# A change to a kernel

A Trainium2 kernel in Tile. Each change is traced through the code before it is run; then its result is given, and at the end why.

## The inputs

From the reference program:

~~~python
D_MODEL = 1024
BATCH = 1
SEQ = 512
DEPTH = 1
CHUNK = 128
RET_HEADS = 4
RET_DK = 128
RET_DV = 256
RET_QK_W = RET_HEADS * RET_DK
RET_V_W = RET_HEADS * RET_DV
SGU_GROUPS = 4
SGU_W = 1024
SGU_GW = SGU_W // SGU_GROUPS
D_FF = 2816
CONV_W = 3
ROPE_BASE = 10000.0
EPS = 1e-6
IN_SPLITS = (RET_QK_W, RET_QK_W, RET_V_W, RET_V_W, SGU_W, SGU_W, D_MODEL, D_MODEL)
IN_W = sum(IN_SPLITS)
kernel_name = "hybrid_retention_sgu_convffn_block"
_drawn_inputs = setup_inputs
def setup_inputs(seed: int = 0) -> dict:
    key = jax.random.key(seed)
    ks = jax.random.split(key, 20)
    f32 = jnp.float32
    nrm = lambda k, shape, s: jax.random.normal(k, shape, f32) * s
    gamma0 = 1.0 - 2.0 ** (-5.0 - np.arange(RET_HEADS, dtype=np.float32))
    logit0 = jnp.asarray(np.log(gamma0) - np.log1p(-gamma0), f32)
    return {
        "x": nrm(ks[0], (BATCH, SEQ, D_MODEL), 1.0),
        "g_pre_mix": 1.0 + nrm(ks[1], (D_MODEL,), 0.05),
        "w_in": nrm(ks[2], (D_MODEL, IN_W), D_MODEL ** -0.5),
        "ret_decay_logit": logit0[None, :] + nrm(ks[3], (2, RET_HEADS), 0.1),
        "sgu_ln_g": 1.0 + nrm(ks[4], (SGU_W,), 0.05),
        "sgu_ln_b": nrm(ks[5], (SGU_W,), 0.02),
        "w_spatial": nrm(ks[6], (SGU_GROUPS, CHUNK, CHUNK), CHUNK ** -0.5),
        "b_spatial": nrm(ks[7], (SGU_GROUPS, CHUNK), 0.02),
        "w_ret_o": nrm(ks[8], (RET_V_W, D_MODEL), RET_V_W ** -0.5),
        "w_sgu_o": nrm(ks[9], (SGU_W, D_MODEL), SGU_W ** -0.5),
        "w_out": nrm(ks[10], (D_MODEL, D_MODEL), D_MODEL ** -0.5),
        "g_post_mix": 1.0 + nrm(ks[11], (D_MODEL,), 0.05),
        "g_pre_ffn": 1.0 + nrm(ks[12], (D_MODEL,), 0.05),
        "w_up": nrm(ks[13], (D_MODEL, 2 * D_FF), D_MODEL ** -0.5),
        "conv_w": nrm(ks[14], (CONV_W, 2 * D_FF), CONV_W ** -0.5),
        "conv_b": nrm(ks[15], (2 * D_FF,), 0.02),
        "w_down": nrm(ks[16], (D_FF, D_MODEL), D_FF ** -0.5),
        "g_post_ffn": 1.0 + nrm(ks[17], (D_MODEL,), 0.05),
    }
def setup_inputs(seed=0):
    import zlib
    import numpy as np
    out = dict(_drawn_inputs(seed))
    spreads = {}
    factors = {'sgu_ln_b': 4.193, 'b_spatial': 4.633, 'conv_b': 3.396}
    for name, (base, spread) in spreads.items():
        noise = np.random.default_rng([zlib.crc32(name.encode()), seed]).standard_normal(out[name].shape)
        drawn = base * np.exp(spread * noise) if base else spread * noise
        out[name] = __import__('jax').numpy.asarray(drawn.astype(out[name].dtype))
    for name, factor in factors.items():
        out[name] = (out[name] * factor).astype(out[name].dtype)
    return out
~~~

## The kernel

This version passes the check below. Parts that the changes do not touch are left out, as marked.

~~~python
from contextlib import ExitStack
import numpy as np
import concourse.bass as bass
import concourse.tile as tile
from concourse import mybir
from concourse.masks import make_identity
from concourse._compat import with_exitstack
F32 = mybir.dt.float32
F32R = mybir.dt.float32r
AF = mybir.ActivationFunctionType
ALU = mybir.AluOpType
P = 128
D = 1024
S = 512
NT = S // P
KD = D // P
DFF = 2816
NF = DFF // P
H = 4
DK = 128
DV = 256
EPS = 1e-6
NW = 146
U0, GATE0, GATE1 = 32, 40, 72
LOOK = 4
NBLK = 76
WARM = 18
RES_OUT = 6
DOWN0 = NW - NF
DP = 9
WHOLE = NF - 2 * DP
EAGER = 7
PRE, FFNG, LNG, LNB = 0, 8, 16, 24
CW, CB = 32, 32 + 3 * 2 * NF
NPAR = CB + 2 * NF
@with_exitstack
def tile_block(ctx: ExitStack, tc, xT, x, wall, par, cs, decay, wsp, bsp, gpost, gffn, out):
    nc = tc.nc
    sb = ctx.enter_context(tc.tile_pool(name="sb", bufs=1))
    pp = ctx.enter_context(tc.tile_pool(name="pp", bufs=8, space=bass.MemoryType.PSUM))
    dp_ = ctx.enter_context(tc.tile_pool(name="dp", bufs=1, space=bass.MemoryType.DRAM))
    uid = [0]
    def nm(s):
        uid[0] += 1
        return f"{s}_{uid[0]}"
    def blk(dt=F32, n="blk", shape=(P, S)):
        return sb.tile(list(shape), dt, tag="blk", bufs=NBLK, name=nm(n))
    def tmp(n="tmp", shape=(P, S)):
        return sb.tile(list(shape), F32, tag="tmp", bufs=6, name=nm(n))
    def halves(n):
        return [blk(n=n), blk(n=n)]
    def small(n, w, bufs=2):
        return sb.tile([P, w], F32, tag=n, bufs=bufs, name=nm(n))
    def ps(shape=(P, S)):
        return pp.tile(list(shape), F32, tag="ps", name=nm("ps"))
    def const(n, shape):
        return sb.tile(list(shape), F32, tag=n, bufs=1, name=n)
    def copy(o, i):
        nc.scalar.activation(out=o, in_=i, func=AF.Copy)
    def as32(t):
        return t.bitcast(F32)
    def split(hi, lo, src):
        copy(hi, src)
        nc.vector.tensor_sub(lo, src, as32(hi))
    RES1 = NW - 22 - 44
    RES0 = RES1 - RES_OUT
    units = []
    i = 0
    while i < NW:
        pair = [(f, i) for f in ("B11", "B21", "T1", "T2", "T3", "T4", "B22")]
        if U0 <= i < GATE0:
            units += pair
            i += 2
        elif GATE0 <= i < GATE1:
            units += pair[:4] + [("blk", i + 2)] + pair[4:] + [("blk", i + 3)]
            i += 4
        elif i == DOWN0:
            for _ in range(2):
                pairs = [[("q", i + j), ("t", i + j)] for j in range(DP)]
                whole = [[("blk", i + DP)], [("blk", i + DP + 1)]]
                for u in pairs[:4] + whole[:1] + pairs[4:6] + whole[1:] + pairs[6:] if i == DOWN0 else pairs + whole:
                    units += u
                i += DP + WHOLE // 2
        else:
            units.append(("blk", i))
            i += 1
    w_ready, w_pos, w_held, w_raw = {}, [0, 0], [0], {}
    def raw_tile():
        return sb.tile([P, 1024], F32, tag="raw", bufs=4, name=nm("raw"))
    def slot(n, at=0, w=1024):
        return sb.tile([P, 1088], F32R, tag="w4", bufs=9, name=nm(n))[:, at : at + w]
    def w_block(i):
        raw = raw_tile() if i else raw0
        resident = RES0 <= i < RES1
        if i > 0:
            nc.sync.dma_start(raw, wall[i])
        if resident:
            hi, lo = [], []
            for c in range(2):
                h_, l_ = blk(F32R, "wh"), blk(F32R, "wl")
                split(h_, l_, raw[:, c * S : (c + 1) * S])
                hi.append(h_)
                lo.append(l_)
        else:
            at = 48 if i >= DOWN0 else 0
            hi, lo = slot("wh", at), slot("wl", at)
            if i == 0:
                pieces = [slice(0, P), slice(P, S), slice(S, 2 * S)]
                for f in pieces:
                    if f.start:
                        nc.sync.dma_start(raw[:, f], wall[i, :, f])
                    (nc.vector.tensor_copy if f.start == 0 else copy)(hi[:, f], raw[:, f])
                for f in pieces:
                    nc.vector.tensor_sub(lo[:, f], raw[:, f], as32(hi[:, f]))
            else:
                split(hi, lo, raw)
        return hi, lo
    def w_form(form, i):
        if form == "B11":
            a, b = raw_tile(), raw_tile()
            nc.sync.dma_start(a, wall[i])
            nc.sync.dma_start(b, wall[i + 1])
            w_raw["B11"], w_raw["B12"] = a[:, :S], a[:, S:]
            w_raw["B22"], w_raw["B21"] = b[:, :S], b[:, S:]
        elif form == "T1":
            t = raw_tile()
            w_raw["T1"], w_raw["T2"], w_raw["T3"], w_raw["T4"] = t[:, :S], t[:, S:], w_raw["B12"], t[:, S:]
            nc.vector.tensor_add(w_raw["T1"], w_raw["B11"], w_raw["B12"])
            nc.vector.tensor_add(w_raw["T3"], w_raw["B12"], w_raw["B22"])
            nc.gpsimd.tensor_tensor(out=w_raw["T2"], in0=w_raw["T1"], in1=w_raw["B22"], op=ALU.add)
        elif form == "T4":
            nc.gpsimd.tensor_tensor(out=w_raw["T4"], in0=w_raw["T2"], in1=w_raw["B21"], op=ALU.add)
        w = slot("wf", 16)
        split(w[:, :S], w[:, S:], w_raw[form])
        return w[:, :S], w[:, S:]
    def w_down(form, i):
        if form == "q":
            raw = w_raw["q"] = raw_tile()
            nc.sync.dma_start(raw, wall[i])
            raw = raw[:, : 3 * 256]
        else:
            b, raw = w_raw["q"], raw_tile()
            two = "p (n c) -> p n c"
            nc.vector.tensor_tensor(
                out=raw[:, :512].rearrange(two, n=2), in0=b[:, :512].rearrange(two, n=2),
                in1=b[:, None, 768:].to_broadcast([P, 2, 256]), op=ALU.add,
            )
            nc.vector.tensor_add(raw[:, 512:768], raw[:, :256], b[:, 256:512])
            nc.vector.tensor_add(raw[:, 768:], raw[:, 512:768], b[:, 512:768])
        w = 768 if form == "q" else 1024
        hi, lo = slot("dh", 48, w), slot("dl", 48, w)
        split(hi, lo, raw)
        return hi, lo
    def w_unit(u):
        return w_block(u[1]) if u[0] == "blk" else w_down(*u) if u[0] in "qt" else w_form(*u)
    def w_size(u):
        return 2 if u[0] in ("blk", "q", "t") else 1
    def w_get(look=LOOK):
        i = w_pos[0]
        w_pos[0] += 1
        room = 2 * look + (2 if w_size(units[i]) == 2 else 0)
        n = sum(w_size(u) for u in units[i : w_pos[1]])
        while w_pos[1] < len(units) and (w_pos[1] <= i or n + w_size(units[w_pos[1]]) <= max(room, 9 if look == LOOK else 0)):
            u = units[w_pos[1]]
            w_ready[w_pos[1]] = w_unit(u)
            w_pos[1] += 1
            n += w_size(u)
        return w_ready.pop(i)
    def mm3(o, ah, al, bh, bl, start, stop):
        nc.tensor.matmul(o, ah, bh, start=start, stop=False)
        nc.tensor.matmul(o, ah, bl, start=False, stop=False)
        nc.tensor.matmul(o, al, bh, start=False, stop=stop)
    part = const("part", [P, NPAR])
    nc.scalar.dma_start(part, par)
    raw0 = raw_tile()
    nc.scalar.dma_start(raw0[:, 0:P], wall[0, :, 0:P])
    wact = const("wact", [P, 16])
    warm = blk(n="warm", shape=(P, P))
    nc.vector.memset(warm, 0.0)
    w16 = warm.bitcast(mybir.dt.bfloat16)
    copy(wact, warm[:, 0:16])
    def col(i):
        return part[:, i : i + 1]
    xh, xl, xg = [], [], {}
    def load_x(k):
        t = tmp("xT")
        nc.sync.dma_start(t, xT[k])
        h_, l_ = blk(F32R, "xh"), blk(F32R, "xl")
        nc.scalar.activation(out=h_, in_=t, func=AF.Copy, scale=col(PRE + k))
        xh.append(h_)
        xl.append(l_)
        return t
    def x_low(k, t):
        nc.vector.scalar_tensor_tensor(
            out=xl[k], in0=t, scalar=col(PRE + k), in1=as32(xh[k]), op0=ALU.mult, op1=ALU.subtract
        )
    def x_scaled(k, t):
        xg[k] = blk(n="xg")
        nc.scalar.activation(out=xg[k], in_=t, func=AF.Copy, scale=col(PRE + k))
    hold = raw_tile()
    nc.vector.memset(hold[:, 0:16], 0.0)
    qk = [ps() for _ in range(8)]
    for _ in range(WARM):
        nc.tensor.matmul(qk[7][:, 0 : 2 * P], w16[:, 0:P], w16, start=True, stop=True)
    xts = []
    for k in range(KD):
        xt = load_x(k)
        xts.append(xt)
        if k:
            x_low(k, xt)
        if k == 2:
            copy(hold[:, 0:16], as32(xl[1])[:, 0:16])
        wh, wl = w_get(1 if k < 4 else LOOK)
        if k == 0:
            x_low(k, xt)
            for a, b in ((wh, xh), (wl, xh), (wh, xl)):
                for m in range(8):
                    nc.tensor.matmul(
                        qk[m], a[:, m * P : (m + 1) * P], b[0], start=a is wh and b is xh, stop=False
                    )
            continue
        if k > 1 and (k - 2) % 4 < 2:
            x_scaled(k - 2, xts[k - 2])
        for m in range(8):
            c = slice(m * P, (m + 1) * P)
            mm3(qk[m], wh[:, c], wl[:, c], xh[k], xl[k], False, k == KD - 1)
    T0, T1 = slice(0, 256), slice(256, 512)
    forms = {n: [] for n in ("S1", "S2", "S3", "S4")}
    def x_forms(k):
        a, b = xg[k], xg[k + 4]
        s_ = blk(n="xs")
        nc.vector.tensor_sub(s_[:, T0], a[:, T1], b[:, T1])
        nc.vector.tensor_sub(s_[:, T1], s_[:, T0], a[:, T0])
        nc.vector.tensor_sub(a[:, T0], a[:, T0], a[:, T1])
        nc.vector.tensor_add(a[:, T1], b[:, T0], s_[:, T1])
        for names, s_ in (("S1", "S2"), s_), (("S3", "S4"), a):
            h_, l_ = blk(F32R, "sh"), blk(F32R, "sl")
            split(h_, l_, s_)
            for n, t in zip(names, (T0, T1)):
                forms[n].append((h_[:, t], l_[:, t]))
    ident = const("ident", [P, P])
    make_identity(nc, ident)
    ones = const("ones", [P, P])
    nc.gpsimd.memset(ones, 1.0)
    wst = blk(n="wst")
    nhalf = const("nhalf", [P, 16])
    nc.gpsimd.memset(nhalf, -0.5)
    def rsqrt(o, v, scale, w):
        t = small("rs", 16, 4)
        nc.gpsimd.tensor_scalar(
            out=t[:, :w], in0=v, scalar1=scale, scalar2=EPS, op0=ALU.mult, op1=ALU.add
        )
        nc.gpsimd.tensor_tensor(out=o, in0=t[:, :w], in1=nhalf[:, :w], op=ALU.pow)
    ss = const("ss", [P, 16])
    for t in range(NT):
        for n in range(2):
            xt = blk(n="x0")
            nc.sync.dma_start(xt, x[t, :, n * S : (n + 1) * S])
            nc.scalar.activation(
                out=xt, in_=xt, func=AF.Square, accum_out=ss[:, 4 * n + t : 4 * n + t + 1]
            )
    nc.vector.tensor_add(ss[:, :NT], ss[:, :NT], ss[:, NT : 2 * NT])
    rstd = const("rstd", [P, NT])
    rsqrt(rstd, ss[:, :NT], 1.0 / D, NT)
    for k in range(2):
        x_forms(k)
    lgt = const("lgt", [P, 8])
    nc.gpsimd.dma_start(lgt, decay.rearrange("a h -> (a h)")[None, :].to_broadcast([P, 8]))
    la, lb, lc, lg = (const(n, [P, 8]) for n in ("la", "lb", "lc", "lg"))
    v = nc.vector
    v.tensor_scalar(out=la, in0=lgt, scalar1=-1.0, scalar2=None, op0=ALU.mult)
    v.tensor_tensor(out=la, in0=la, in1=lgt, op=ALU.min)
    nc.scalar.activation(out=la, in_=la, func=AF.Exp)
# ... lines 274 to 288 left out
    raw = []
# ... lines 290 to 305 left out
    rbc = blk(n="rbc")
# ... lines 307 to 312 left out
    v.tensor_mul(sinr, sinr, rbc)
    def iota(o, pattern, base, mult):
        nc.gpsimd.iota(
            o, pattern=pattern, base=base, channel_multiplier=mult,
            allow_small_or_imprecise_dtypes=True,
        )
    (dp, dn), (xp, xn) = halves("dd"), halves("xx")
    def clip(o, i, op):
        v.tensor_scalar(out=o, in0=i, scalar1=0.0, scalar2=None, op0=op)
# ... lines 322 to 337 left out
    def powers(o, p, n, h):
        v.tensor_scalar(out=o, in0=p, scalar1=lg[:, h : h + 1], scalar2=None, op0=ALU.mult)
        v.scalar_tensor_tensor(
            out=o, in0=n, scalar=lg[:, 4 + h : 5 + h], in1=o, op0=ALU.mult, op1=ALU.add
        )
        nc.scalar.activation(out=o, in_=o, func=AF.Exp)
        return o
    def rotary(m):
        a, b = blk(n="rot"), tmp("rb")
        v.tensor_mul(a, raw[m], cosr)
        v.tensor_mul(b[0:64], raw[m][64:128], sinr[64:128])
        v.tensor_mul(b[64:128], raw[m][0:64], sinr[0:64])
        v.tensor_add(a, a, b)
        return a
    def parts(src, n):
        h_, l_ = blk(F32R, n), blk(F32R, n)
        split(h_, l_, src)
        return h_, l_
    hd = {}
    def prep(h):
        k = rotary(4 + h)
        kp = parts(k, "k")
        q = rotary(h)
        qp = parts(q, "q")
        xi = powers(tmp("xi"), xp, xn, h)
        v.tensor_mul(q, q, xi)
        hd[h] = [qp, kp, parts(q, "qx"), k]
    def k_rows(h):
        k = hd[h][3]
        p = ps()
        for t in range(NT):
            nc.tensor.transpose(p[:, t * P : (t + 1) * P], k[:, t * P : (t + 1) * P], ident)
        kt = tmp("kt")
        v.tensor_mul(
            kt.rearrange("p (t d) -> p t d", t=NT),
            p.rearrange("p (t d) -> p t d", t=NT),
            zt[:, h, :, None].to_broadcast([P, NT, P]),
        )
        hd[h][3] = parts(kt, "kz")
# ... lines 377 to 390 left out
    def v_evac(acc, nh):
        for t in range(NT):
            h_, l_ = blk(F32R, "vh"), blk(F32R, "vl")
            nc.scalar.activation(out=h_, in_=acc[t], func=AF.Copy, scale=rstd[:, t : t + 1])
            v.scalar_tensor_tensor(
                out=l_, in0=acc[t], scalar=rstd[:, t : t + 1], in1=as32(h_),
                op0=ALU.mult, op1=ALU.subtract,
            )
            vh[t, nh], vl[t, nh] = h_, l_
# ... lines 400 to 422 left out
    def states(h):
        nh, e = h // 2, slice((h % 2) * DV, (h % 2 + 1) * DV)
        kh, kl = hd[h][3]
        s = ps()
        for d in range(2):
            for i in range(2):
                t = 2 * d + i
                c = slice(t * P, (t + 1) * P)
                mm3(s[:, d * DV : (d + 1) * DV], kh[:, c], kl[:, c], vh[t, nh][:, e], vl[t, nh][:, e],
                    i == 0, i == 1)
        return parts(s, "st")
# ... lines 434 to 469 left out
    def sv_evac(acc, nh):
        for t in range(NT):
            z = blk(n="sv")
            nc.scalar.activation(
                out=z, in_=acc[t], func=AF.Gelu_apprx_tanh, scale=rstd[:, t : t + 1]
            )
            v.bn_stats(out=sst[:, t, nh, :], in_=z)
            svz[t, nh] = z
        if nh == 1:
            for t in range(NT):
                v.bn_aggr(out=smv[:, t, :], in_=sst[:, t].rearrange("p a b -> p (a b)"))
            rsqrt(srstd, smv[:, :, 1], 1.0, NT)
    def sv_norm():
        for t in range(NT):
            for q in range(2):
                z = svz[t, q]
                v.tensor_scalar(
                    out=z, in0=z, scalar1=smv[:, t, 0:1], scalar2=srstd[:, t : t + 1],
                    op0=ALU.subtract, op1=ALU.mult,
                )
    ogh, ogl = [], []
    def transposed(src, hi, lo):
        for f in range(4):
            p = ps()
            for t in range(NT):
                nc.tensor.transpose(p[:, t * P : (t + 1) * P], src[t][:, f * P : (f + 1) * P], ident)
            h_, l_ = blk(F32R, "gh"), blk(F32R, "gl")
            split(h_, l_, p)
            hi.append(h_)
            lo.append(l_)
    def g_evac(acc, nh):
        for t in range(NT):
            g = tmp("g")
            nc.scalar.activation(out=g, in_=acc[t], func=AF.Silu, scale=rstd[:, t : t + 1])
            v.tensor_mul(o_sb[t, nh], o_sb[t, nh], g)
        transposed([o_sb[t, nh] for t in range(NT)], ogh, ogl)
    for h in range(H):
# ... lines 507 to 515 left out
        for _ in gen:
            pass
        (v_evac, sv_evac, sv_evac, g_evac)[h](acc, (1, 0, 1, 0)[h])
    for n, acc in enumerate(t_group()):
        if n < 2:
            for k in (n + 2, n + 6):
                t = tmp("xT")
                nc.gpsimd.dma_start(t, xT[k])
                x_scaled(k, t)
            x_forms(n + 2)
    sv_norm()
    g_evac(acc, 1)
    def f_block(ah, al, n, between=None):
        wh, wl = w_get()
        o = ps()
        for k in range(n):
            if between and k == n // 2:
                between()
            c = slice(k * P, (k + 1) * P)
            mm3(o, wh[:, c], wl[:, c], ah[k], al[k], k == 0, k == n - 1)
        return o
    class Pair:
        def __init__(self, func, alloc):
            self.func, self.t = func, [alloc(), alloc()]
            self.b = [ps() for _ in range(3)]
        def product(self, b, act, first, w=None):
            wh, wl = w or w_get()
            o = self.b[b][:, T0]
            for k in range(4):
                c = slice(k * P, (k + 1) * P)
                h_, l_ = act(k)
                for n, (w_, a_) in enumerate(((wh, h_), (wh, l_), (wl, h_))):
                    nc.tensor.matmul(
                        o, w_[:, c], a_, start=first and k == n == 0, stop=k == 3 and n == 2,
                        skip_group_check=True,
                    )
            return o
        @staticmethod
        def x(first, t):
            return lambda k: (xh[first + k][:, t], xl[first + k][:, t])
        @staticmethod
        def s(n):
            return lambda k: forms[n][k]
        def part1(self):
            c0, c1 = self.t
            o = self.product(0, self.x(0, T0), True)
            copy(c0[:, T0], o)
            o = self.product(1, self.x(4, T0), True)
            v.tensor_add(c0[:, T0], o, c0[:, T0])
            self.product(2, self.s("S1"), True)
            o = self.product(0, self.s("S2"), False)
            copy(c1[:, T0], o)
            v.tensor_mul(c0[:, T0], c0[:, T0], rbc[:, T0])
        def part2(self):
            c0, c1 = self.t
            o = self.product(0, self.s("S3"), False)
            copy(c1[:, T1], o)
            v.tensor_sub(c1[:, T1], self.b[2][:, T0], c1[:, T1])
            self.w = w_get(), w_get()
        def part3(self):
            c0, c1 = self.t
            o = self.product(0, self.x(4, T1), False, self.w[0])
            v.tensor_mul(c0[:, T1], o, rbc[:, T1])
            nc.scalar.activation(out=c0, in_=c0, func=self.func)
            o = self.product(2, self.s("S4"), False, self.w[1])
            v.tensor_sub(c1[:, T0], o, c1[:, T0])
            v.tensor_mul(c1, c1, rbc)
            nc.scalar.activation(out=c1, in_=c1, func=self.func)
    nc.sync.dma_start(wst, wsp)
    bst = blk(n="bst")
    nc.gpsimd.dma_start(bst, bsp.rearrange("g p -> (g p)")[None, :].to_broadcast([P, S]))
    rw = ps()
    nc.tensor.matmul(rw, ones, wst, start=True, stop=True)
    rws = blk(n="rws")
    copy(rws, rw)
    uT, late = [], None
    for j in range(KD // 2):
        p = Pair(AF.Gelu_apprx_tanh, lambda: blk(n="u"))
        p.part1()
        if late:
            late.part3()
        p.part2()
        late = p
        uT += p.t
    yh, yl = [], []
    def mix(j):
        gs = slice((j // 2) * P, (j // 2 + 1) * P)
        add = tmp("add", (P, P))
        v.scalar_tensor_tensor(
            out=add, in0=rws[:, gs], scalar=col(LNB + j), in1=bst[:, gs],
            op0=ALU.mult, op1=ALU.add,
        )
        o = ps()
        for t in range(NT):
# ... lines 610 to 615 left out
            )
        m = tmp("mix")
        v.scalar_tensor_tensor(
            out=m.rearrange("p (t q) -> p t q", t=NT),
            in0=o.rearrange("p (t q) -> p t q", t=NT),
            scalar=col(LNG + j),
            in1=add[:, None, :].to_broadcast([P, NT, P]),
            op0=ALU.mult,
            op1=ALU.add,
        )
        v.tensor_mul(uT[j], m, uT[j])
        h_, l_ = blk(F32R, "yh"), blk(F32R, "yl")
        split(h_, l_, uT[j])
        yh.append(h_)
        yl.append(l_)
    def gated_pair(ah, al, late=None):
        p = Pair(AF.Sigmoid, lambda: tmp("sig"))
        p.part1()
        if late:
            late.part3()
        o = [f_block(ah, al, KD)]
        p.part2()
        o.append(f_block(ah, al, KD, p.part3))
        return zip(o, p.t)
    r = []
    for j in range(KD // 2):
        for o, t in gated_pair(ogh, ogl, late if j == 0 else None):
            b = blk(n="r")
            v.tensor_mul(b, o, t)
            r.append(b)
        mix(2 * j)
        mix(2 * j + 1)
    mh, ml = [], []
    for j in range(KD // 2):
        for i, (o, t) in enumerate(gated_pair(yh, yl)):
            v.tensor_mul(t, o, t)
            nc.gpsimd.tensor_tensor(out=t, in0=t, in1=r[2 * j + i], op=ALU.add)
            h_, l_ = blk(F32R, "mh"), blk(F32R, "ml")
            split(h_, l_, t)
            mh.append(h_)
            ml.append(l_)
    def bcast(src, n):
        t = halves(n)
        for i in range(2):
            nc.gpsimd.dma_start(t[i], src[None, i * S : (i + 1) * S].to_broadcast([P, S]))
        return t
    class Down:
        def __init__(self, ah, al, nk, res):
            self.a, self.nk, self.res = (ah, al), nk, res
            self.acc = [[ps(), ps()] for _ in range(NT)]
            for k in range(nk - res):
                wh, wl = w_get()
                for t in range(NT):
                    for n in range(2):
                        f = slice(n * S, (n + 1) * S)
                        self.mms(t, k, n, wh[:, f], wl[:, f])
            self.held = [w_get() for _ in range(res)]
        def mms(self, t, k, n, bh, bl):
            c = slice(t * P, (t + 1) * P)
            ah, al = self.a[0][k][:, c], self.a[1][k][:, c]
            o = self.acc[t][n]
            nc.tensor.matmul(o, ah, bh, start=k == 0, stop=False)
            nc.tensor.matmul(o, ah, bl, start=False, stop=False)
            nc.tensor.matmul(o, al, bh, start=False, stop=k == self.nk - 1)
        def finish(self, t, n):
            for i, (wh, wl) in enumerate(self.held):
                self.mms(t, self.nk - self.res + i, n, wh[n], wl[n])
            return self.acc[t][n]
    def mean_square(q, i, p):
        j = tmp("junk")
        nc.scalar.activation(out=j, in_=p, func=AF.Square, scale=D ** -0.5, accum_out=q[:, i : i + 1])
    def row_scale(q):
        s_, o = small("qs", 1, 4), small("qr", 1, 4)
        v.scalar_tensor_tensor(
            out=s_, in0=q[:, 0:1], scalar=EPS, in1=q[:, 1:2], op0=ALU.add, op1=ALU.add
        )
        nc.gpsimd.tensor_tensor(out=o, in0=s_, in1=nhalf[:, 0:1], op=ALU.pow)
        return o
    gpm = bcast(gpost, "gpm")
    h2h, h2l = [], []
    x1 = [[dp_.tile([P, S], F32, tag=f"x1_{t}{n}", name=f"x1_{t}{n}") for n in range(2)] for t in range(NT)]
    for k in range(KD):
        h2h.append(blk(F32R, "h2h"))
        h2l.append(blk(F32R, "h2l"))
    def norms(t, acc):
        xt = halves("x1")
        for n in range(2):
            nc.sync.dma_start(xt[n], x[t, :, n * S : (n + 1) * S])
        q = small("q", 2, 4)
        for n in range(2):
            mean_square(q, n, acc[n])
        sc = row_scale(q)
        q = small("q", 2, 4)
        for n in range(2):
            z = tmp("z")
            v.scalar_tensor_tensor(
                out=z, in0=acc[n], scalar=sc, in1=gpm[n], op0=ALU.mult, op1=ALU.mult
            )
            v.tensor_add(xt[n], xt[n], z)
            mean_square(q, n, xt[n])
            nc.gpsimd.dma_start(x1[t][n], xt[n])
        sc = row_scale(q)
        zs = []
        for n in range(2):
            z = tmp("xn")
            v.tensor_scalar(
                out=z, in0=xt[n], scalar1=sc, scalar2=None, op0=ALU.mult
            )
            zs.append(z)
        return zs
    def turn(t, zs):
        c = slice(t * P, (t + 1) * P)
        for n in range(2):
            p = ps()
            for f in range(4):
                nc.tensor.transpose(p[:, f * P : (f + 1) * P], zs[n][:, f * P : (f + 1) * P], ident)
            for f in range(4):
                k = 4 * n + f
                pf = p[:, f * P : (f + 1) * P]
                nc.scalar.activation(
                    out=h2h[k][:, c], in_=pf, func=AF.Copy, scale=col(FFNG + k)
                )
                v.scalar_tensor_tensor(
                    out=h2l[k][:, c], in0=pf, scalar=col(FFNG + k), in1=as32(h2h[k][:, c]),
                    op0=ALU.mult, op1=ALU.subtract,
                )
    EARLY = 4
    early_w, early_o = [], []
    def early(e, q):
        if q == 0:
            early_w.append(w_get(1))
            early_o.append(ps())
        wh, wl = early_w[e]
        f = slice(q * 256, (q + 1) * 256)
        for k in range(KD):
            c = slice(k * P, (k + 1) * P)
            mm3(early_o[e][:, f], wh[:, c], wl[:, c], h2h[k][:, f], h2l[k][:, f], k == 0, k == KD - 1)
    dn_ = Down(mh, ml, KD, RES_OUT)
    zs = {}
    for t in range(NT):
        acc = [dn_.finish(t, 0)]
        if t > 1:
            turn(t - 2, zs[t - 2])
        acc.append(dn_.finish(t, 1))
        zs[t] = norms(t, acc)
    early(0, 0)
    turn(2, zs[2])
    for e in range(1, EARLY):
        early(e, 0)
    turn(3, zs[3])
    for e in range(EARLY):
        early(e, 1)
    gp, dforms = [], []
    def conv(o, m):
        c = tmp("cv")
        nc.scalar.activation(
            out=c, in_=o, func=AF.Identity, scale=col(CW + 3 * m + 1), bias=col(CB + m)
        )
        v.scalar_tensor_tensor(
            out=c[:, 1:S], in0=o[:, 0 : S - 1], scalar=col(CW + 3 * m), in1=c[:, 1:S],
            op0=ALU.mult, op1=ALU.add,
        )
        v.scalar_tensor_tensor(
            out=c[:, 0 : S - 1], in0=o[:, 1:S], scalar=col(CW + 3 * m + 2), in1=c[:, 0 : S - 1],
            op0=ALU.mult, op1=ALU.add,
        )
        return c
    def gated(ca, cb):
        nc.scalar.activation(out=ca, in_=ca, func=AF.Gelu_apprx_tanh)
        gp.append(blk(n="gp"))
        v.tensor_mul(gp[-1], ca, cb)
    def two_parts(t):
        h_, l_ = blk(F32R, "fh"), blk(F32R, "fl")
        split(h_, l_, t)
        return h_, l_
    def down_forms(j):
        a, b = gp[2 * j], gp[2 * j + 1]
        first = blk(F32R, "fa")
        split(first[:, T0], first[:, T1], a[:, T0])
        s_ = blk(n="fs")
        v.tensor_sub(s_[:, T0], a[:, T1], b[:, T1])
        v.tensor_sub(s_[:, T1], s_[:, T0], a[:, T0])
        v.tensor_sub(a[:, T0], a[:, T0], a[:, T1])
        v.tensor_add(a[:, T1], b[:, T0], s_[:, T1])
        bh, bl = two_parts(b)
        sh, sl = two_parts(s_)
        th, tl = two_parts(a)
        dforms.append({
            "A11": (first[:, T0], first[:, T1]), "A12": (bh[:, T0], bl[:, T0]), "A22": (bh[:, T1], bl[:, T1]),
            "S1": (sh[:, T0], sl[:, T0]), "S2": (sh[:, T1], sl[:, T1]),
            "S3": (th[:, T0], tl[:, T0]), "S4": (th[:, T1], tl[:, T1]),
        })
    for i in range(NF):
        cc = []
        for s_ in range(2):
            e = 2 * i + s_
            o = early_o[e] if e < EARLY else f_block(h2h, h2l, KD)
            cc.append(conv(o, e))
        gated(*cc)
        if i % 2 and i // 2 < EAGER:
            down_forms(i // 2)
    UNITS = (("q", 0, "A11"), ("q", 2, "A12"), ("q", 1, "S4"), ("t", 0, "S1"), ("t", 2, "S2"), ("t", 1, "S3"), ("t", 3, "A22"))
    M1, M2, M3, M5, M6, M7, M4, M8 = range(8)
    whole = []
    def products(m, j, steps={}):
        for n, (unit, at, act) in enumerate(UNITS):
            if n in (0, 3):
                wh, wl = w_get()
            if j == 0:
                m[n] = ps()
            f = slice(at * 256, (at + 1) * 256)
            ah, al = dforms[j][act]
            for t in range(2):
                c = slice(t * P, (t + 1) * P)
                o = m[n][:, t * 256 : (t + 1) * 256]
                for i, (a_, w_) in enumerate(((ah, wh), (ah, wl), (al, wh))):
                    nc.tensor.matmul(
                        o, a_[:, c], w_[:, f], start=j == t == i == 0,
                        stop=j == DP - 1 and i == 2 and n not in (M2, M3, M4), skip_group_check=True,
                    )
            steps.get(n, lambda: None)()
    def add_whole(m, t, g, w, last=False):
        wh, wl = w
        c = slice(t * P, (t + 1) * P)
        for n, b in enumerate(((M2, M3), (M4, M8))[t // 2]):
            o = m[b][:, (t % 2) * 256 : (t % 2 + 1) * 256]
            for k in range(2):
                f = slice(k * S + n * 256, k * S + (n + 1) * 256)
                ah, al = whole[2 * g + k]
                for i, (a_, w_) in enumerate(((ah, wh), (ah, wl), (al, wh))):
                    nc.tensor.matmul(
                        o, a_[:, c], w_[:, f], start=b == M8 and t == 2 and g == k == i == 0,
                        stop=last and k == 1 and i == 2, skip_group_check=True,
                    )
    m = {}
    m[M8] = ps()
    late = list(range(EAGER, DP))
    c11, c12, c21, c22 = c4 = [blk(n="c") for _ in range(4)]
    e1, e3, uu, yy = tmp("e1"), tmp("e3"), tmp("uu"), tmp("yy")
    def after6():
        v.tensor_add(uu, m[M6], e1)
        v.tensor_sub(c12, m[M5], uu)
        v.tensor_add(c12, c12, e3)
    def after7():
        v.tensor_add(e1, m[M7], uu)
        v.tensor_sub(yy, m[M5], e1)
        v.tensor_add(c22, c22, yy)
# ... lines 863 to 884 left out
    def first_share(t):
        zg.append(blk(n="zg"))
        for i in range(2):
            src = c4[2 * (t // 2) + i][:, (t % 2) * 256 : (t % 2 + 1) * 256]
            j = tmp("junk")
            nc.scalar.activation(out=j[:, :256], in_=src, func=AF.Square, scale=D ** -0.5, accum_out=qn[t][:, 2 + i : 3 + i])
            v.tensor_mul(zg[t][:, i * 256 : (i + 1) * 256], src, gpf[0][:, i * 256 : (i + 1) * 256])
        v.tensor_add(qn[t][:, 0:1], qn[t][:, 2:3], qn[t][:, 3:4])
    m = {}
    e1, uu, xx, yy = tmp("e1"), tmp("uu"), tmp("xx"), tmp("yy")
    def after6():
        v.tensor_add(uu, m[M6], e1)
        v.tensor_sub(xx, m[M5], uu)
    def after7():
        v.tensor_add(uu, m[M7], uu)
        v.tensor_sub(yy, m[M5], uu)
    steps = {M1: lambda: copy(e1, m[M1]), M6: after6, M7: after7}
    for j in range(DP):
        products(m, j, steps if j == DP - 1 else {})
        if 1 < j < 2 + NT:
            first_share(j - 2)
    ww = [w_get(), w_get()]
    m[M8] = ps()
    for t in range(NT):
        xt = halves("x1")
        for n in range(2):
            nc.sync.dma_start(xt[n], x1[t][n])
        for g in range(2):
            add_whole(m, t, g, ww[g], g == 1)
        z, zs_ = tmp("z"), tmp("zs")
        for i, (b, e) in enumerate((((M2, e1), (M3, xx)), ((M4, uu), (M8, yy)))[t // 2]):
            f = slice((t % 2) * 256, (t % 2 + 1) * 256)
            v.tensor_add(z[:, i * 256 : (i + 1) * 256], m[b][:, f], e[:, f])
        mean_square(qn[t], 1, z)
        v.tensor_mul(zs_, z, gpf[1])
        sc = row_scale(qn[t])
        zt = (zg[t], zs_)
        for i, (a, b) in enumerate(((0, 512), (512, 768), (768, 1024)) if t == NT - 1 else ((0, 512), (512, 1024))):
            f = slice(a % S, a % S + b - a)
            o = zt[a // S][:, f]
            v.scalar_tensor_tensor(
                out=o, in0=o, scalar=sc, in1=xt[a // S][:, f], op0=ALU.mult, op1=ALU.add
            )
            (nc.sync, nc.scalar)[i % 2].dma_start(out[t, :, a:b], o)
def _parts(a, n, w):
    k = a.shape[0] // P
    return a.reshape(k, P, n, w).transpose(2, 1, 0, 3).reshape(n, P, k * w)
def _rows(a):
    return a.reshape(a.shape[0] // P, P, a.shape[1])
def _pairs(a):
    return a.reshape(4, 2, P, S).transpose(0, 2, 1, 3).reshape(4, P, 2 * S)
def _inter(a, b):
    return np.stack([a, b], 1).reshape(2 * a.shape[0], *a.shape[1:])
def _two(a):
    b = _parts(a, 8, P).reshape(4, 2, P, 2, S)
    return np.stack([
        np.concatenate([b[:, 0, :, 0], b[:, 1, :, 0]], -1), np.concatenate([b[:, 1, :, 1], b[:, 0, :, 1]], -1),
    ], 1)
def _gates(a, w):
    return np.concatenate([_two(a), _parts(w, 8, P).reshape(4, 2, P, 1024)], 1).reshape(16, P, 1024)
def _quads(a):
    b = a.reshape(DP, 2, P, 2, 256)
    return np.concatenate([b[:, 0, :, 0], b[:, 1, :, 1], b[:, 1, :, 0], b[:, 0, :, 1]], -1)
def _down(a):
    r = 2 * DP * P
    return np.concatenate([
        p for n in range(2) for c in [a[:, n * S : (n + 1) * S]]
        for p in (_quads(c[:r]), c[r:].reshape(WHOLE // 2, 2, P, S).transpose(0, 2, 1, 3).reshape(-1, P, 1024))
    ])
def _cols(a):
    return np.ascontiguousarray(a.reshape(-1, P).T)
def _rope():
    half = DK // 2
    inv = (1.0 / (np.float32(10000.0) ** (np.arange(half, dtype=np.float32) / np.float32(half)))).astype(np.float32)
    ang = (np.arange(S, dtype=np.float32)[None, :] * inv[:, None]).astype(np.float32).astype(np.float64)
    c, s = np.cos(ang), np.sin(ang)
    return np.stack([np.concatenate([c, c]), np.concatenate([s, -s])]).astype(np.float32)
def kernel(**inputs):
    import concourse.bacc as bacc
    from concourse.bass_utils import run_bass_kernel_spmd
    i = {k: np.asarray(v_) for k, v_ in inputs.items()}
    x = i["x"][0]
    w = i["w_in"]
    q, k, vv, g, u, sv, ar, asg = np.split(w, [512, 1024, 2048, 3072, 4096, 5120, 6144], axis=1)
    up = i["w_up"]
    wall = np.concatenate([
        _rows(np.concatenate([q, k], 1)),
        _pairs(vv[:, :S]), _pairs(vv[:, S:]),
        _pairs(sv[:, :S]), _pairs(sv[:, S:]),
        _pairs(g[:, :S]), _pairs(g[:, S:]),
        _two(u).reshape(8, P, 1024),
        _gates(ar, i["w_ret_o"]),
        _gates(asg, i["w_sgu_o"]),
        _rows(i["w_out"]),
        _inter(_parts(up[:, :DFF], NF, P), _parts(up[:, DFF:], NF, P)),
        _down(i["w_down"]),
    ])
    assert wall.shape == (NW, P, 1024)
    cw = i["conv_w"].reshape(3, 2, NF, P).transpose(3, 2, 1, 0).reshape(P, -1)
    cb = i["conv_b"].reshape(2, NF, P).transpose(2, 1, 0).reshape(P, -1)
    par = np.concatenate([
        _cols(i["g_pre_mix"]), _cols(i["g_pre_ffn"]), _cols(i["sgu_ln_g"]), _cols(i["sgu_ln_b"]), cw, cb,
    ], 1)
    arrays = {
        "xT": x.T.reshape(KD, P, S),
        "x": x.reshape(NT, P, D),
        "wall": wall,
        "par": par,
        "cs": _rope(),
        "decay": i["ret_decay_logit"],
        "wsp": i["w_spatial"].transpose(2, 0, 1).reshape(P, S),
        "bsp": i["b_spatial"],
        "gpost": i["g_post_mix"],
        "gffn": i["g_post_ffn"],
    }
    arrays = {n: np.ascontiguousarray(a) for n, a in arrays.items()}
    nc = bacc.Bacc("TRN2", target_bir_lowering=False, num_devices=1, dynamic_dma_scratch_size=2048)
    args = [
        nc.dram_tensor(n, a.shape, mybir.dt.from_np(a.dtype), kind="ExternalInput").ap()
        for n, a in arrays.items()
    ]
    o = nc.dram_tensor("out", (NT, P, D), F32, kind="ExternalOutput").ap()
    with tile.TileContext(nc) as tc:
        tile_block(tc, *args, o)
    r = run_bass_kernel_spmd(nc, [arrays], core_ids=[0])
    return r.results[0]["out"].reshape(1, S, D)
~~~

## The check

Each version is built for the chip and then run in the instruction-level simulator with its race detector on. The run must end, and the outputs must be finite and agree with the reference within bounds. A version can fail by a data race, a semaphore race, a deadlock, NaN or inf, wrong values, a read of memory that it has not written, or a refusal by the build. The simulator fills memory that was never written with NaN and refuses most reads of bytes that still belong to an earlier tile. Tile gives a tile its slot at its first write; tiles of one tag take their slots in the order in which the code first writes them, while other ready work may be reordered; a deadlock over slots is found when the kernel is built.

## Change 1, to the kernel above

~~~diff
--- before.py
+++ after.py
@@ -30,6 +30,8 @@
 DP = 9
 WHOLE = NF - 2 * DP
 EAGER = 7
+UP0 = DOWN0 - 2 * NF
+COUPLES = [(i, i + 1) for i in range(3, 21, 2)]
 PRE, FFNG, LNG, LNB = 0, 8, 16, 24
 CW, CB = 32, 32 + 3 * 2 * NF
 NPAR = CB + 2 * NF
@@ -64,16 +66,22 @@
         nc.vector.tensor_sub(lo, src, as32(hi))
     RES1 = NW - 22 - 44
     RES0 = RES1 - RES_OUT
+    FORMS = ("B11", "B21", "T1", "T2", "T3", "T4", "B22")
     units = []
     i = 0
     while i < NW:
-        pair = [(f, i) for f in ("B11", "B21", "T1", "T2", "T3", "T4", "B22")]
+        pair = [(f, i) for f in FORMS]
         if U0 <= i < GATE0:
             units += pair
             i += 2
         elif GATE0 <= i < GATE1:
             units += pair[:4] + [("blk", i + 2)] + pair[4:] + [("blk", i + 3)]
             i += 4
+        elif i == UP0 + 2 * COUPLES[0][0]:
+            for a, b in COUPLES:
+                pair = [(f, UP0 + 2 * a) for f in FORMS]
+                units += pair[:4] + [("sum", UP0 + 2 * b)] + pair[4:] + [("sum", UP0 + 2 * b + 1)]
+            i = UP0 + 2 * COUPLES[-1][1] + 2
         elif i == DOWN0:
             for _ in range(2):
                 pairs = [[("q", i + j), ("t", i + j)] for j in range(DP)]
@@ -151,10 +159,20 @@
         hi, lo = slot("dh", 48, w), slot("dl", 48, w)
         split(hi, lo, raw)
         return hi, lo
+    def w_sum(i):
+        raw = raw_tile()
+        nc.sync.dma_start(raw, wall[i])
+        hi, lo = slot("wh"), slot("wl")
+        copy(hi, raw)
+        nc.scalar.activation(out=lo, in_=raw, func=AF.Copy, scale=-1.0)
+        nc.gpsimd.dma_start(as32(lo), wall[i], accum_op=ALU.add)
+        return hi, lo
     def w_unit(u):
-        return w_block(u[1]) if u[0] == "blk" else w_down(*u) if u[0] in "qt" else w_form(*u)
+        if u[0] in ("blk", "sum"):
+            return (w_block if u[0] == "blk" else w_sum)(u[1])
+        return (w_down if u[0] in "qt" else w_form)(*u)
     def w_size(u):
-        return 2 if u[0] in ("blk", "q", "t") else 1
+        return 2 if u[0] in ("blk", "sum", "q", "t") else 1
     def w_get(look=LOOK):
         i = w_pos[0]
         w_pos[0] += 1
@@ -226,8 +244,8 @@
             mm3(qk[m], wh[:, c], wl[:, c], xh[k], xl[k], False, k == KD - 1)
     T0, T1 = slice(0, 256), slice(256, 512)
     forms = {n: [] for n in ("S1", "S2", "S3", "S4")}
-    def x_forms(k):
-        a, b = xg[k], xg[k + 4]
+    def x_forms(k, a=None, b=None, forms=forms):
+        a, b = a or xg[k], b or xg[k + 4]
         s_ = blk(n="xs")
         nc.vector.tensor_sub(s_[:, T0], a[:, T1], b[:, T1])
         nc.vector.tensor_sub(s_[:, T1], s_[:, T0], a[:, T0])
@@ -535,8 +553,9 @@
             mm3(o, wh[:, c], wl[:, c], ah[k], al[k], k == 0, k == n - 1)
         return o
     class Pair:
-        def __init__(self, func, alloc):
-            self.func, self.t = func, [alloc(), alloc()]
+        def __init__(self, func, alloc, a=None, scale=None):
+            self.func, self.t, self.scale = func, [alloc(), alloc()], scale
+            self.h, self.l, self.forms = a or (xh, xl, forms)
             self.b = [ps() for _ in range(3)]
         def product(self, b, act, first, w=None):
             wh, wl = w or w_get()
@@ -550,12 +569,10 @@
                         skip_group_check=True,
                     )
             return o
-        @staticmethod
-        def x(first, t):
-            return lambda k: (xh[first + k][:, t], xl[first + k][:, t])
-        @staticmethod
-        def s(n):
-            return lambda k: forms[n][k]
+        def x(self, first, t):
+            return lambda k: (self.h[first + k][:, t], self.l[first + k][:, t])
+        def s(self, n):
+            return lambda k: self.forms[n][k]
         def part1(self):
             c0, c1 = self.t
             o = self.product(0, self.x(0, T0), True)
@@ -565,7 +582,8 @@
             self.product(2, self.s("S1"), True)
             o = self.product(0, self.s("S2"), False)
             copy(c1[:, T0], o)
-            v.tensor_mul(c0[:, T0], c0[:, T0], rbc[:, T0])
+            if self.scale is not None:
+                v.tensor_mul(c0[:, T0], c0[:, T0], self.scale[:, T0])
         def part2(self):
             c0, c1 = self.t
             o = self.product(0, self.s("S3"), False)
@@ -575,12 +593,16 @@
         def part3(self):
             c0, c1 = self.t
             o = self.product(0, self.x(4, T1), False, self.w[0])
-            v.tensor_mul(c0[:, T1], o, rbc[:, T1])
-            nc.scalar.activation(out=c0, in_=c0, func=self.func)
+            if self.scale is None:
+                copy(c0[:, T1], o)
+            else:
+                v.tensor_mul(c0[:, T1], o, self.scale[:, T1])
+                nc.scalar.activation(out=c0, in_=c0, func=self.func)
             o = self.product(2, self.s("S4"), False, self.w[1])
             v.tensor_sub(c1[:, T0], o, c1[:, T0])
-            v.tensor_mul(c1, c1, rbc)
-            nc.scalar.activation(out=c1, in_=c1, func=self.func)
+            if self.scale is not None:
+                v.tensor_mul(c1, c1, self.scale)
+                nc.scalar.activation(out=c1, in_=c1, func=self.func)
     nc.sync.dma_start(wst, wsp)
     bst = blk(n="bst")
     nc.gpsimd.dma_start(bst, bsp.rearrange("g p -> (g p)")[None, :].to_broadcast([P, S]))
@@ -590,7 +612,7 @@
     copy(rws, rw)
     uT, late = [], None
     for j in range(KD // 2):
-        p = Pair(AF.Gelu_apprx_tanh, lambda: blk(n="u"))
+        p = Pair(AF.Gelu_apprx_tanh, lambda: blk(n="u"), None, rbc)
         p.part1()
         if late:
             late.part3()
@@ -629,7 +651,7 @@
         yh.append(h_)
         yl.append(l_)
     def gated_pair(ah, al, late=None):
-        p = Pair(AF.Sigmoid, lambda: tmp("sig"))
+        p = Pair(AF.Sigmoid, lambda: tmp("sig"), None, rbc)
         p.part1()
         if late:
             late.part3()
@@ -692,11 +714,13 @@
         nc.gpsimd.tensor_tensor(out=o, in0=s_, in1=nhalf[:, 0:1], op=ALU.pow)
         return o
     gpm = bcast(gpost, "gpm")
-    h2h, h2l = [], []
+    h2h, h2l, h2 = [], [], []
+    h2forms = {n: [] for n in ("S1", "S2", "S3", "S4")}
     x1 = [[dp_.tile([P, S], F32, tag=f"x1_{t}{n}", name=f"x1_{t}{n}") for n in range(2)] for t in range(NT)]
     for k in range(KD):
         h2h.append(blk(F32R, "h2h"))
         h2l.append(blk(F32R, "h2l"))
+        h2.append(blk(n="h2"))
     def norms(t, acc):
         xt = halves("x1")
         for n in range(2):
@@ -731,14 +755,12 @@
                 nc.tensor.transpose(p[:, f * P : (f + 1) * P], zs[n][:, f * P : (f + 1) * P], ident)
             for f in range(4):
                 k = 4 * n + f
-                pf = p[:, f * P : (f + 1) * P]
                 nc.scalar.activation(
-                    out=h2h[k][:, c], in_=pf, func=AF.Copy, scale=col(FFNG + k)
+                    out=h2[k][:, c], in_=p[:, f * P : (f + 1) * P], func=AF.Copy, scale=col(FFNG + k)
                 )
-                v.scalar_tensor_tensor(
-                    out=h2l[k][:, c], in0=pf, scalar=col(FFNG + k), in1=as32(h2h[k][:, c]),
-                    op0=ALU.mult, op1=ALU.subtract,
-                )
+                if t % 2:
+                    d = slice((t - 1) * P, (t + 1) * P)
+                    split(h2h[k][:, d], h2l[k][:, d], h2[k][:, d])
     EARLY = 4
     early_w, early_o = [], []
     def early(e, q):
@@ -805,15 +827,30 @@
             "S1": (sh[:, T0], sl[:, T0]), "S2": (sh[:, T1], sl[:, T1]),
             "S3": (th[:, T0], tl[:, T0]), "S4": (th[:, T1], tl[:, T1]),
         })
-    for i in range(NF):
-        cc = []
-        for s_ in range(2):
-            e = 2 * i + s_
-            o = early_o[e] if e < EARLY else f_block(h2h, h2l, KD)
-            cc.append(conv(o, e))
-        gated(*cc)
+    def tile_done(i, o):
+        gated(*(conv(t, 2 * i + s_) for s_, t in enumerate(o)))
         if i % 2 and i // 2 < EAGER:
             down_forms(i // 2)
+    for k in range(4):
+        x_forms(k, h2[k], h2[k + 4], h2forms)
+    couples = dict(COUPLES)
+    i = 0
+    while i < NF:
+        if i in couples:
+            p = Pair(None, lambda: tmp("c"), (h2h, h2l, h2forms))
+            p.part1()
+            o = [f_block(h2h, h2l, KD)]
+            p.part2()
+            o.append(f_block(h2h, h2l, KD, p.part3))
+            tile_done(i, p.t)
+            tile_done(i + 1, o)
+            i += 2
+        else:
+            o = []
+            for e in (2 * i, 2 * i + 1):
+                o.append(early_o[e] if e < EARLY else f_block(h2h, h2l, KD))
+            tile_done(i, o)
+            i += 1
     UNITS = (("q", 0, "A11"), ("q", 2, "A12"), ("q", 1, "S4"), ("t", 0, "S1"), ("t", 2, "S2"), ("t", 1, "S3"), ("t", 3, "A22"))
     M1, M2, M3, M5, M6, M7, M4, M8 = range(8)
     whole = []
@@ -940,6 +977,13 @@
     return np.stack([
         np.concatenate([b[:, 0, :, 0], b[:, 1, :, 0]], -1), np.concatenate([b[:, 1, :, 1], b[:, 0, :, 1]], -1),
     ], 1)
+def _up(a):
+    for i, _ in COUPLES:
+        b, c = a[2 * i].reshape(P, 2, S), a[2 * i + 1].reshape(P, 2, S)
+        a[2 * i : 2 * i + 2] = np.stack([
+            np.concatenate([b[:, 0], c[:, 0]], -1), np.concatenate([c[:, 1], b[:, 1]], -1),
+        ])
+    return a
 def _gates(a, w):
     return np.concatenate([_two(a), _parts(w, 8, P).reshape(4, 2, P, 1024)], 1).reshape(16, P, 1024)
 def _quads(a):
@@ -976,7 +1020,7 @@
         _gates(ar, i["w_ret_o"]),
         _gates(asg, i["w_sgu_o"]),
         _rows(i["w_out"]),
-        _inter(_parts(up[:, :DFF], NF, P), _parts(up[:, DFF:], NF, P)),
+        _up(_inter(_parts(up[:, :DFF], NF, P), _parts(up[:, DFF:], NF, P))),
         _down(i["w_down"]),
     ])
     assert wall.shape == (NW, P, 1024)
~~~

### Trace

1. The diff, in order.
- Constants: UP0 = 124 - 44 = 80; COUPLES = (3,4), (5,6) … (19,20), nine couples. NBLK and EAGER stay 76 and 7.
- `units`: a branch at index 86 emits B/T forms and two "sum" units per couple.
- `w_sum`: one raw tile, two w4 slots, an accumulating DMA on gpsimd. `w_unit` and `w_size` know "sum".
- `x_forms` takes a, b and forms.
- `Pair` takes operands and an optional scale; `rbc` is passed by the old callers.
- Eight `h2` tiles of tag blk are added; `turn` writes h2, then splits two row tiles at a time into h2h/h2l.
- The up loop: four `x_forms` calls build h2forms, couples use Pair (3 banks, 2 tmp "c"), and `tile_done` does conv, gated and down_forms.
- Host: `_up` repacks blocks 2i, 2i+1 of each couple's first tile.

2. Unit order against use. For couple (3,4), B11, B21, T1, T2 come from wall[86] and wall[87], then sum 88, T3, T4, B22, sum 89. Consumption: part1 takes four, the first f_block one (88), part2 takes S3's unit plus two, the second f_block one (89). The index ends at 80 + 40 + 2 = 122; blocks 122 and 123 follow, then 124 = DOWN0. The orders agree on the first, middle (11,12) and last trip.

3. Does `_up` store what B11..B22 expect? `_two` gives [b0 half0 | b1 half0], [b1 half1 | b0 half1]. `_up` gives [b[:,0] | c[:,0]], [c[:,1] | b[:,1]]. The right side is concatenated before the assignment, so the views are not overwritten early. Same layout.

4. `w_sum`. hi = rounded raw; lo = rounded(-raw) = -hi, then lo += wall[i] yields raw - hi. The Trainium skill's DMA page allows accumulation only from GpSimd, and this is `nc.gpsimd.dma_start`. Both sides are float32, so there is no cast. The same page warns that an accumulating DMA beside another access of its bytes loses data: the activation writing lo precedes it and the matmul follows it, both through the same tile, so Tile's tracked dependencies order them. Whether the builder objects to float32 bytes later read as F32R is not shown by these lines; no fault rests on it.

5. Is `turn` complete? t = 0 writes h2[k][:, 0:128]; t = 1 writes 128:256, and the split covers 0:256. t = 3 covers 256:512. `early(e, 0)` reads f = 0:256 after turn(1); `early(e, 1)` reads 256:512 after turn(3). Every byte is written before its read.

6. `Pair` without scale: c0[:, T0] is complete after part1; c0[:, T1] comes from `copy`; c1[:, T1] from part2 and c1[:, T0] from part3's sub. No half is missed. `self.forms` is h2forms, with 4 entries per name. The in-place writes to h2[0..3] in x_forms come after the splits that read them. PSUM: 3 banks for Pair plus 2 for f_blocks is 5 of 8.

7. Tag blk during Down and norms: mh/ml 16, h2h/h2l/h2 24, residents 12, gpm 2, x1 pairs a few. About 58 to 60 of 76, so the eight new tiles fit there.

8. Tag blk in the up loop. What lives throughout? h2h and h2l: 16, read by `f_block(h2h, h2l, KD)` up to i = 21. h2forms: `h_, l_ = blk(F32R, "sh"), blk(F32R, "sl")` twice per k, four k: 16, read until the couple (19,20). The h2 tiles are dead after x_forms. Base: 32 slots. Before the change the base was 16.

9. What does one `down_forms(j)` hold? `first` 1, bh, bl, sh, sl, th, tl 6: seven kept in dforms until the down products. Transients are gp a, gp b and s_. In write order above 7j: gp pair 2, first 3, s_ 4, bh/bl 6, b free 5, sh/sl 7, s_ free 6, th/tl 8, a free 7. Peak 7j + 8, rest 7j + 7.

10. Check the count on the old code. j = 6: 16 + 42 + 8 = 66; rest 65; gp 14..21 add eight: 73 of 76. That fits, which agrees with NBLK = 76.

11. New code by trips. j = 0 (tiles 0,1): peak 32 + 8 = 40. j = 3: 32 + 29 = 61. j = 5 (tiles 10,11): peak 32 + 43 = 75, rest 32 + 42 = 74. Tile 12: gp[12] makes 75. Tile 13: gp[13] makes 76. `down_forms(6)` then needs `first`: a 77th slot.

12. Can something free a slot? Candidates: h2h/h2l need tile 21; h2forms need couple (19,20); dforms 0..5 need the down products; gp[12] and gp[13] need down_forms(6) itself. So only progress of the up loop through couple (19,20) could help. Can it run ahead while `first` waits? The next blk writes in code order are those of down_forms(6), then gp[14]. First writes of a tag keep code order, so gp[14] waits too, and its two conv tiles (tag tmp, 6 slots) stay held.

13. Tag tmp then. Tile 14 holds 2. Couple (15,16): c0 and c1 make 4; conv of tile 15 makes 6, and then c0, c1 are free: 4. gp[15] waits, so both conv tiles stay. Conv of tile 16 makes 6, and gp[16] waits as well. Couple (17,18): `copy(c0[:, T0], o)` is the first write of a tmp tile and has no slot. Its Pair cannot go on, nor can (19,20), so the last readers of h2forms never issue. The cycle is: `first` waits for h2forms' release, that waits for couple (19,20), that waits for tmp, that waits for gp[14], that waits behind `first`.

14. Could h2forms be released per k or half? Each Pair reads all four k of S1..S4 until the last couple, so all 16 stay. Even without them complete by tile 21, the full demand would be 32 + 49 + 8 = 89 against 76. Reordering other work does not lower the count.

15. Weighing. Layout, unit order, halves and the accumulating DMA trace clean; the open point in step 4 is only possible. The slot cycle in steps 11 to 13 holds on every schedule and would be found when the kernel is built. The forecast is a deadlock over tag blk, starting at `down_forms(6)`.

Verdict before the run: it deadlocks (chance of passing: 4 in 100).

### Result

The version deadlocked.

~~~text
DeadlockException: Deadlock detected!
Tile fa_1151_6675 (needed by I-6676, InstActivation from kernel.py::61) is waiting for a slot of tag 'blk' of pool 'sb' (bufs=76); all of that tag's slots are held by fa_1003_5747, fa_1040_5979, fa_1077_6211, fa_1114_6443, fa_912_5193, fa_966_5515, fh_1005_5755, fh_1007_5759, fh_1009_5763, fh_1042_5987, fh_1044_5991, fh_1046_5995, fh_1079_6219, fh_1081_6223, fh_1083_6227, fh_1116_6451, fh_1118_6455, fh_1120_6459, fh_914_5201, fh_916_5205, fh_918_5209, fh_968_5523, fh_970_5527, fh_972_5531, fl_1006_5756, fl_1008_5760, fl_1010_5764, fl_1043_5988, fl_1045_5992, fl_1047_5996, fl_1080_6220, fl_1082 [cut]
Tile c_1191_6918 (needed by I-6938, InstActivation from kernel.py::61) is waiting for a slot of tag 'tmp' of pool 'sb' (bufs=6); all of that tag's slots are held by cv_1159_6695, cv_1160_6699, cv_1185_6896, cv_1186_6900, cv_1188_6907, cv_1189_6911.
Tile ps_1232_7202 (needed by I-7203, InstMatmult from kernel.py::188) is waiting for a slot of tag 'ps' of pool 'pp' (bufs=8); all of that tag's slots are held by ps_1193_6920, ps_1194_6921, ps_1195_6922, ps_1206_7001, ps_1213_7057, ps_1222_7132, ps_1223_7133, ps_1224_7134.
Tile wf_1225_7135 (needed by I-7136, InstActivation from kernel.py::61) is waiting for a slot of tag 'w4' of pool 'sb' (bufs=9); all of that tag's slots are held by wf_1178_6814, wf_1182_6838, wf_1183_6842, wf_1196_6923, wf_1207_7026, wf_1211_7050, wf_1212_7054, wh_1209_7045, wl_1210_7046.
Tile raw_1236_7247 (needed by I-7248, InstDMACopy from kernel.py::147) is waiting for a slot of tag 'raw' of pool 'sb' (bufs=4); all of that tag's slots are held by raw_1201_6972, raw_1226_7164, raw_1229_7196, raw_1233_7227.
If the tiles on a line above must be live at the same time, raise bufs= for their tag or give some of them another tag.
  line 1051, in kernel: with tile.TileContext(nc) as tc:
~~~

## Trying a fix

Steps 11 to 13 found it: `fa_1151` is the `first` of `down_forms(6)`, `c_1191` is step 13's stuck tmp tile, and bufs=76 is full. The blk list is cut. A repair must lower blk demand until couple (19,20) ends; deferring some `down_forms` calls keeps all nine couples.

~~~diff
--- before.py
+++ after.py
@@ -31,4 +31,5 @@
 WHOLE = NF - 2 * DP
 EAGER = 7
+IN_LOOP = 4
 UP0 = DOWN0 - 2 * NF
 COUPLES = [(i, i + 1) for i in range(3, 21, 2)]
@@ -830,5 +831,5 @@
     def tile_done(i, o):
         gated(*(conv(t, 2 * i + s_) for s_, t in enumerate(o)))
-        if i % 2 and i // 2 < EAGER:
+        if i % 2 and i // 2 < IN_LOOP:
             down_forms(i // 2)
     for k in range(4):
@@ -852,4 +853,6 @@
             tile_done(i, o)
             i += 1
+    for j in range(IN_LOOP, EAGER):
+        down_forms(j)
     UNITS = (("q", 0, "A11"), ("q", 2, "A12"), ("q", 1, "S4"), ("t", 0, "S1"), ("t", 2, "S2"), ("t", 1, "S3"), ("t", 3, "A22"))
     M1, M2, M3, M5, M6, M7, M4, M8 = range(8)
~~~

Until couple (19,20) ends, blk holds 32 + 28 + gp 8..18, which is 71 of 76. After the loop, even with h2h and h2l unreleased, 58 held slots rise to a peak of 74 in `down_forms(6)`, and `late` still starts at 7. The new order touches no other tag. The main risk is a fault the deadlock hid: the F32R use of bytes that the accumulating DMA writes, or a numerical bound. A pass is somewhat likelier than not. Chance of passing: 66 in 100.

The patched version was refused by the build.

~~~text
DOES NOT COMPILE: [INTERNAL_ERROR] [NCC_INLA001] Unhandled exception with message: === BIR verification failed ===
Reason: Instruction output is consumed by FP32r matmult I-5400 but is not rounded to FP32r
Instruction: I-5245
Opcode: DMACopy
Instruction Source: (DMACopy: I-5245)Source Kernel "kernel:"File "kernel.py",line 169
Output index: 0
Argument AP:
Access Pattern: [[1088,128],[1,1024]]
Offset: 0
Memory Location: {wl_932_5242}@SB<0,204800>(128x4352)#Internal DebugInfo: <wl_932_5242||[128, 1088]>
[cut]
~~~

### A second try, on top of the first

The first try removed the deadlock: the build got past the slots, and a fault that it hid now shows. The verifier refuses I-5245, the DMACopy at line 169 that writes `wl_932_5242`, because FP32r matmul I-5400 consumes bytes not rounded to FP32r. In `w_sum`, `lo` is an F32R slot first written by an activation, but its last writer is `nc.gpsimd.dma_start(as32(lo), wall[i], accum_op=ALU.add)`, through a float32 view. The change added that line; trace step 4 left the point open. Everywhere else printed, low parts are written by a compute instruction with an F32R output. A repair can end with such a write. Summing in `raw` and copying into `lo` supplies it, keeps the accumulating DMA, and takes no further tile or VectorE work.

~~~diff
--- before.py
+++ after.py
@@ -166,6 +166,7 @@
         hi, lo = slot("wh"), slot("wl")
         copy(hi, raw)
-        nc.scalar.activation(out=lo, in_=raw, func=AF.Copy, scale=-1.0)
-        nc.gpsimd.dma_start(as32(lo), wall[i], accum_op=ALU.add)
+        nc.scalar.activation(out=raw, in_=as32(hi), func=AF.Copy, scale=-1.0)
+        nc.gpsimd.dma_start(raw, wall[i], accum_op=ALU.add)
+        copy(lo, raw)
         return hi, lo
     def w_unit(u):
~~~

`raw` becomes minus `hi`, the DMA adds the block, and `copy(lo, raw)` rounds the remainder into F32R, so no DMA output reaches a matmul directly. Dependencies on `hi`, `raw` and `lo` order the load, the reads, the accumulation and the copy. Each `raw` tile stays held until that copy, but the copy waits only for an earlier w4 release, so no cycle appears. Remaining risks are the simulator's handling of the accumulation and numerical bounds. A pass looks likely. Chance of passing: 80 in 100.

The patched version passed the check.

The run confirms that both faults are cured for the check; the patched version was not run on a chip. All nine couples and the accumulating DMA stay. `down_forms(4)` to `down_forms(6)` now come after the up loop in code order, and `w_sum` gains a copy. "no DMA output reaches a matmul directly" is false: `wst` does, in float32. "waits only for an earlier w4 release" omits the accumulating DMA.

## Why change 1 failed

The first fault's deciding rule, stated with the check, is that a tag's tiles are first written in code order. Before the change only `h2h` and `h2l` were held from the start of the up loop to its end, and blk fitted; the change also holds the 16 tiles of `h2forms` until couple (19,20). The second rule is in the build's refusal: here, the low part that the DMA from `wall` writes and an FP32r matmul reads must be written rounded to FP32r. Before the change every such low part in the printed lines came from a compute instruction with an F32R output.

On a chip. The build stops while the instructions are being ordered, so no program exists and nothing reaches a chip.

The trace in hindsight. The forecast of a deadlock was right, and steps 11 to 13 decided it.

Step 7 is false in "residents 12" and "About 58 to 60": each of the six resident blocks takes two `wh` and two `wl`, so 24, giving at most 16 + 24 + 24 + 2 = 66, or 68 with one x1 pair, still under 76.

Step 14 is false in "32 + 49 + 8 = 89" as the demand while `h2forms` is held: the last couple's reads end before tile 19 is gated, so only `gp[14]` to `gp[18]` add to 81, making 86, still over 76.

Step 4 is false in "no fault rests on it", and step 15 in "the open point in step 4 is only possible": once the deadlock was gone, the build refused the write through `as32(lo)`.

To carry over. When a change adds long-lived tiles to a shared tag, recount the tag at each later step that keeps tiles, and check whether the instructions that would free the new ones come later in code order than the first write lacking a slot. A doubt about the dtype through which a tile is written deserves the same check before it is set aside.
